# A change to a kernel

A Trainium2 kernel in raw Bass. Each change is traced through the code before it is run; then its result is given, and at the end why.

## The inputs

From the reference program:

~~~python
D_MODEL = 1024
BATCH = 1
SEQ = 256
DEPTH = 2
CHUNK = 64
N_MIXERS = 2
NORM_EPS = 1e-6
ATTN_HEADS = 16
ATTN_KV_HEADS = 4
ATTN_HEAD_DIM = 64
ATTN_GROUP = ATTN_HEADS // ATTN_KV_HEADS
ATTN_WINDOW = 128
WINDOW_CHUNKS = ATTN_WINDOW // CHUNK
ROPE_THETA = 10000.0
ATTN_IN_DIM = (ATTN_HEADS + 2 * ATTN_KV_HEADS) * ATTN_HEAD_DIM
HGRN_HEADS = 8
HGRN_KEY_DIM = D_MODEL // HGRN_HEADS
HGRN_VAL_DIM = D_MODEL // HGRN_HEADS
HGRN_IN_DIM = 4 * D_MODEL
PEER_HEADS = 8
PEER_N_KEYS = 128
PEER_N_EXPERTS = PEER_N_KEYS * PEER_N_KEYS
PEER_TOPK = 16
PEER_QUERY_DIM = 256
PEER_HALF = PEER_QUERY_DIM // 2
PEER_BLOCK = 128
N_ATTN_LAYERS = (DEPTH + N_MIXERS - 1) // N_MIXERS
N_HGRN_LAYERS = DEPTH // N_MIXERS
kernel_name = "hybrid_swa_hgrn2_peer_trunk"
_drawn_inputs = setup_inputs
def setup_inputs(seed: int = 0) -> dict:
    key = jax.random.key(seed)
    ks = jax.random.split(key, 16)
    f32 = jnp.float32
    nrm = lambda k, shape, scale: jax.random.normal(k, shape, f32) * scale
    return {
        'x': nrm(ks[0], (BATCH, SEQ, D_MODEL), 1.0),
        'mixer_norm': 1.0 + nrm(ks[1], (DEPTH, D_MODEL), 0.01),
        'attn_w_in': nrm(ks[2], (N_ATTN_LAYERS, D_MODEL, ATTN_IN_DIM), D_MODEL ** -0.5),
        'attn_sinks': nrm(ks[3], (N_ATTN_LAYERS, ATTN_HEADS), 0.5),
        'attn_w_out': nrm(ks[4], (N_ATTN_LAYERS, ATTN_HEADS * ATTN_HEAD_DIM, D_MODEL), (ATTN_HEADS * ATTN_HEAD_DIM) ** -0.5),
        'hgrn_w_in': nrm(ks[5], (N_HGRN_LAYERS, D_MODEL, HGRN_IN_DIM), D_MODEL ** -0.5),
        'hgrn_lb_raw': nrm(ks[6], (N_HGRN_LAYERS, HGRN_HEADS * HGRN_KEY_DIM), 0.5),
        'hgrn_out_norm': 1.0 + nrm(ks[7], (N_HGRN_LAYERS, HGRN_VAL_DIM), 0.01),
        'hgrn_w_out': nrm(ks[8], (N_HGRN_LAYERS, D_MODEL, D_MODEL), D_MODEL ** -0.5),
        'ffn_norm': 1.0 + nrm(ks[9], (DEPTH, D_MODEL), 0.01),
        'peer_w_q': nrm(ks[10], (DEPTH, D_MODEL, PEER_HEADS * PEER_QUERY_DIM), D_MODEL ** -0.5),
        'peer_sub_keys': nrm(ks[11], (DEPTH, PEER_HEADS, 2, PEER_N_KEYS, PEER_HALF), PEER_HALF ** -0.5),
        'peer_u': nrm(ks[12], (DEPTH, PEER_N_EXPERTS, D_MODEL), D_MODEL ** -0.5),
        'peer_v': nrm(ks[13], (DEPTH, PEER_N_EXPERTS, D_MODEL), D_MODEL ** -0.5),
        'final_norm': 1.0 + nrm(ks[14], (D_MODEL,), 0.01),
    }
def setup_inputs(seed=0):
    import zlib
    import numpy as np
    out = dict(_drawn_inputs(seed))
    spreads = {}
    factors = {'mixer_norm': 6.552,
     'attn_sinks': 8.0,
     'hgrn_out_norm': 42.442,
     'ffn_norm': 25.16,
     'peer_sub_keys': 2.669,
     'peer_u': 2.932,
     'final_norm': 33.047}
    for name, (base, spread) in spreads.items():
        noise = np.random.default_rng([zlib.crc32(name.encode()), seed]).standard_normal(out[name].shape)
        drawn = base * np.exp(spread * noise) if base else spread * noise
        out[name] = __import__('jax').numpy.asarray(drawn.astype(out[name].dtype))
    for name, factor in factors.items():
        out[name] = (out[name] * factor).astype(out[name].dtype)
    return out
~~~

## The kernel

This version passes the check below. Parts that the changes do not touch are left out, as marked.

~~~python
from contextlib import ExitStack
import numpy as np
import concourse.bass as bass
from concourse import mybir
F32 = mybir.dt.float32
U32 = mybir.dt.uint32
U8 = mybir.dt.uint8
ALU = mybir.AluOpType
ACT = mybir.ActivationFunctionType
AX = mybir.AxisListType.X
P = 128
TILES = 2
D = 1024
KT = D // P
EPS = 1e-6
HALF = 512
ITERS = 4
GQ, HD = 4, 64
QK = (GQ + 1) * HD
AW = (GQ + 2) * HD
# ... lines 21 to 25 left out
PH, KEYS, TOPK = 8, 128, 16
WIDE, NARROW, KEY_BITS = 4, 4, 7
# ... lines 28 to 51 left out
class Pair:
    def __init__(self, pe, copy, score, dve, exp):
        self.pe, self.copy, self.score, self.dve, self.exp = pe, copy, score, dve, exp
# ... lines 55 to 70 left out
class InOrder:
    def __init__(self, engine, done):
        self.engine, self.done, self.n = engine, done, 0
# ... lines 74 to 76 left out
    def mark(self, instruction):
        self.n += 1
        instruction.then_inc(self.done, 1)
    def hold(self):
        self.engine.wait_ge(self.done, self.n)
    def __call__(self, instruction):
        self.mark(instruction)
        self.hold()
def bands(ap, n):
    return ap.rearrange("p (n w) -> p n w", n=n)
# ... lines 87 to 113 left out
def last_use_of_place(load):
    return max(m for m in range(load) if UNIT_PLACE[m] == UNIT_PLACE[load])
def factors_before(tile, i):
    per = LEVELS + 1
# ... lines 118 to 124 stand in the diff
            return ctx.enter_context(nc.sbuf_tensor(name, shape, dtype))
        def ps(name, shape):
            return ctx.enter_context(nc.psum_tensor(name, shape, F32))
        def sem(name):
            return ctx.enter_context(nc.semaphore(name))
        ring = sb("ring", [P, RING * 2 * D])
        wmix = sb("wmix", [P, UNIT_HOMES + 1, 2 * D])
        wroute = sb("wroute", [P, ITERS, (KT + 1) * RHC * P])
        h = sb("h", [P, TILES, D])
# ... lines 134 to 141 stand in the diff
        lbr = sb("lbr", [P, 8])
        lbe = sb("lbe", [P, 8])
        lbp = sb("lbp", [P, 8])
        lb = sb("lb", [P, 8])
# ... lines 146 to 154 left out
        rstd = sb("rstd", [P, 1])
        warm = sb("warm", [P, 2])
        rroute = sb("rroute", [P, TILES])
# ... lines 158 to 194 left out
        vA = bands(part(ITERS * HD), ITERS)
        kA = bands(part(ITERS * CHUNK), ITERS)
        mx, mxs, nm, sink_d, sink_e, den, den_s, rden = (bands(part(2 * GQ), 2) for _ in range(8))
        cos_t, sin_t = bands(part(TILES * HD), TILES), bands(part(TILES * HD), TILES)
        amask = part(128 + 192)
        stash = bands(part(ITERS * AW), ITERS)
# ... lines 201 to 205 left out
        kq = bands(part(2 * 4 * P), 2)
        scT = part(2 * P)
        state = bands(part(ITERS * 2 * P), ITERS)
# ... lines 209 to 214 left out
        rot_head = part(2 * QK)
        rqk_head = bands(part(2 * 3 * P), 2)
        pT_head = part(2 * HALF)
        a_on_head = bands(part(GQ * HD), 2)
        qkT_b = part(3 * P)
        a_oT_head = bands(picks[:, 0], 2)
        part = cut(xTs[:, 0].rearrange("p k t -> p (k t)"))
        rot_slots = part(2 * QK)
        rqk_slots = part(3 * P)
        pT = xTs[:, 0].rearrange("p k t -> p (k t)")
        prob = xn[:, 1].rearrange("p (g s) -> p g s", g=GQ)
        a_oT_slots, a_on_slots = prob[:, 0:2, CHUNK:CHUNK + P], prob[:, 2:4, CHUNK:CHUNK + P]
        def rot(n):
            room = rot_head if n < ITERS else rot_slots
            return room[:, 0:QK], room[:, QK:2 * QK]
# ... lines 230 to 237 left out
        def in_fours(tile, k):
            return bands(xn[:, tile], HH)[:, :, k * P:(k + 1) * P]
# ... lines 240 to 255 left out
        acc = ps("acc", [P, D])
        y = ps("y", [P, D])
        rbank = ps("rbank", [P, HALF])
        ab = ps("ab", [P, 2, HALF])
# ... lines 260 to 266 stand in the diff
        whgrn_in = [sem(f"whgrn_in{k}") for k in range(UNIT_PLACES)]
        whgrn_out_in = sem("whgrn_out_in")
        wroute_in = [sem(f"wroute_in{k}") for k in range(ITERS)]
        slot_in = [sem(f"slot_in{k}") for k in range(RING)]
        out_done = sem("out_done")
        dve_done, act_done = sem("dve_done"), sem("act_done")
        h_ready, ss_ready, ims_ready, rstd_ready = sem("h_ready"), sem("ss_ready"), sem("ims_ready"), sem("rstd_ready")
        norm_done, gain0_in = sem("norm_done"), sem("gain0_in")
        xT_ps, xT_route, xT_mix = sem("xT_ps"), sem("xT_route"), sem("xT_mix")
        lb_zero, lb_exp, lb_ready = sem("lb_zero"), sem("lb_exp"), sem("lb_ready")
        zeros_ready, cleared, warm_ready = sem("zeros_ready"), sem("cleared"), sem("warm_ready")
        half_rows, half_square, half_out = sem("half_rows"), sem("half_square"), sem("half_out")
        dots_ready, diag_ready, slots_free = sem("dots_ready"), sem("diag_ready"), sem("slots_free")
        coef_ready, v_added = sem("coef_ready"), sem("v_added")
        y_half, h_half, first_eight_done = sem("y_half"), sem("h_half"), sem("first_eight_done")
        late_v = [sem("late_v0"), sem("late_v1")]
        a_stash, a_ahead = sem("a_stash"), sem("a_ahead")
        a_proj, a_v, a_rope, a_qkT_ps, a_qkT = sem("a_proj"), sem("a_v"), sem("a_rope"), sem("a_qkT_ps"), sem("a_qkT")
        a_score, a_nm, a_exp = sem("a_score"), sem("a_nm"), sem("a_exp")
        a_pT_ps, a_pT_act, a_pT_dve = sem("a_pT_ps"), sem("a_pT_act"), sem("a_pT_dve")
        a_o, a_on_ready, a_oT_ps, a_oT_ready = sem("a_o"), sem("a_on_ready"), sem("a_oT_ps"), sem("a_oT_ready")
        a_outproj = sem("a_outproj")
        h_proj, h_act, h_gs, h_odd = sem("h_proj"), sem("h_act"), sem("h_gs"), sem("h_odd")
        h_factors, h_score = sem("h_factors"), sem("h_score")
        h_decayed, h_decayedT_ps, h_decayedT = sem("h_decayed"), sem("h_decayedT_ps"), sem("h_decayedT")
        h_o, h_sq, h_ims, h_rstd = sem("h_o"), sem("h_sq"), sem("h_ims"), sem("h_rstd")
        h_on_ready, h_oT_ps, h_oT_ready = sem("h_on_ready"), sem("h_oT_ps"), sem("h_oT_ready")
        h_outproj, unit_moved = sem("h_outproj"), sem("unit_moved")
        r_proj, r_qT, r_score, r_top = sem("r_proj"), sem("r_qT"), sem("r_score"), sem("r_top")
        r_done, r_gate, g_shift, g_exp = sem("r_done"), sem("r_gate"), sem("g_shift"), sem("g_exp")
        ROPE = ((cos_t, cos), (sin_t, sin))
        EARLY = ((amask, masks_attn), (sink_t[:], sinks.to_broadcast([P, 4 * GQ])))
        LATE = ((lbr[:], lb_raw), (place[:].rearrange("p c a -> p (c a)"), place_in.to_broadcast([P, 2 * TOPK])), (hmask[:], masks_hgrn),
                (ogain[:], out_gain))
        def win0(g):
            return ring[:, g * AIN:(g + 1) * AIN]
# ... lines 303 to 314 left out
            return ring[:, k * 2 * D:k * 2 * D + D]
        def v_rows(k):
            return ring[:, k * 2 * D + D:(k + 1) * 2 * D]
        def own_tile(p):
# ... lines 319 to 324 stand in the diff
            return (ab[:, 0], ab[:, 1], cbank[:]) if g % 2 == 0 else (acc[:, 0:HALF], acc[:, HALF:D], rbank[:])
        def ahead_bank(g):
            return (acc[:, 0:HALF], acc[:, HALF:D], rbank[:], cbank[:])[g]
        def heads_of(u):
# ... lines 329 to 337 left out
        def bank_of(u, c):
            if u % UNITS == 0:
                return (rbank, cbank)[c][:, 0:P]
            if u % UNITS == 1:
                return ab[:, 0, c * P:(c + 1) * P]
# ... lines 343 to 347 left out
        def _(sp):
            def load_unit(x):
                place, (j, half) = UNIT_PLACE[x], unit_part(x)
                tile, i = x // 16, x // 4 % ITERS
                if x < UNIT_HOMES:
                    sp.wait_ge(a_outproj, ITERS + 1 + x)
                elif place < UNIT_HOMES:
                    sp.wait_ge(h_proj, last_use_of_place(x) + 1)
                elif place == MOVED_PLACE:
                    sp.wait_ge(r_score, CHUNKS + 4)
                else:
                    sp.wait_ge(r_score, CHUNKS + (6 if place < UNIT_HOMES + 2 else 5))
                sp.dma_start(unit_weights(place), hgrn_in[heads_at(tile, i) * 2 + j][:, half * 2 * D:(half + 1) * 2 * D]).then_inc(whgrn_in[place], 16)
            def load_hgrn_out(tile, i):
                n = tile * ITERS + i
                if n > 0:
                    sp.wait_ge(h_outproj, n)
                else:
                    sp.wait_ge(a_outproj, 2 * ITERS)
                sp.dma_start(bands(wmix[:, UNIT_HOMES], HH), hgrn_out[heads_at(tile, i)]).then_inc(whgrn_out_in, 16)
            def load_route(layer, pair):
                if layer and pair == 0:
                    sp.wait_ge(r_score, CHUNKS + 3)
                elif layer and pair == 1:
                    sp.wait_ge(unit_moved, MOVES)
                elif layer:
                    sp.wait_ge(h_proj, 18 if pair == 3 else 22)
                sp.dma_start(wroute[:, pair], route_w[layer * ITERS + pair]).then_inc(wroute_in[pair], 16)
            def hgrn_loads(p, q):
                tile = 1 - own_tile(p)
                for i in range(ITERS):
                    r = q - HEAD - HGRN_PERIOD * i
# ... lines 380 to 403 stand in the diff
            load_route(0, 1)
            load_route(0, 3)
            load_route(0, 2)
            for p in range(PHASES):
                for q in range(PER):
# ... lines 409 to 416 left out
                    if q in UNIT_LOADS.get(p, {}):
                        load_unit(UNIT_LOADS[p][q])
                    if p == 0:
                        if q == 103:
# ... lines 421 to 430 stand in the diff
        def _(pool):
            half_experts = experts.rearrange("e (h d) -> (e h) d", h=2)
            pool.memset(warm[:], 1.0).then_inc(warm_ready, 1)
            pool.memset(zeros, 0.0).then_inc(zeros_ready, 1)
            pool.wait_ge(xT_ps, 4)
# ... lines 436 to 461 left out
            for j in range(2):
# ... lines 463 to 465 left out
                ).then_inc(late_v[j], 16)
        @block.scalar
        def _(act):
            link = InOrder(act, act_done)
            def copy(to, of, scale=1.0):
                return act.activation(to, of, ACT.Copy, scale=scale)
            def norm_squares(k, tile, to=None):
                act.activation(xn[:, tile] if to is None else to, h[:, tile], ACT.Square, accum_out=ss[:]).then_inc(ss_ready, 1)
            def norm_sqrt(k, to):
                act.wait_ge(ims_ready, k + 1)
                act.activation(to, ims[:], ACT.Sqrt).then_inc(rstd_ready, 1)
# ... lines 477 to 479 left out
            def exps(n, w, source, to):
                g2 = n % 2
                act.wait_ge(a_nm, n + 1)
                for g in range(GQ):
                    act.activation(to(g), source(g), ACT.Exp, bias=nm[:, g2, g:g + 1], accum_out=den[:, g2, g:g + 1])
# ... lines 485 to 491 stand in the diff
                copy(qkT(g), banks0(g)[1][:, 0:3 * P]).then_inc(a_qkT, 1)
            def exp0(g):
                side = sm[:, g % 2 * HALF:(g % 2 + 1) * HALF]
                exps(g, P, lambda c: bands(side, GQ)[:, c], lambda c: bands(side, GQ)[:, c])
            def pT0(g):
                act.wait_ge(a_pT_ps, g + 1)
                copy(pT_head[:, g % 2 * HALF:(g % 2 + 1) * HALF], banks0(g)[1]).then_inc(a_pT_act, 1)
            def oT0(g):
                act.wait_ge(a_oT_ps, g + 1)
                copy(a_oT(g), bands(banks0(g)[2][:, 256:512], 2)).then_inc(a_oT_ready, 1)
            def stash_qkv(g):
                act.wait_ge(a_ahead, GROUP_AHEAD[g])
                copy(stash[:, g], ahead_bank(g)[:, 0:AW]).then_inc(a_stash, 1)
            def attention(i, r):
                n = ITERS + i
                if r == 13:
                    act.wait_ge(a_qkT_ps, n + 1)
                    copy(qkT(n), ab[:, 1, 0:3 * P]).then_inc(a_qkT, 1)
# ... lines 510 to 514 left out
                elif r == 24:
                    act.wait_ge(a_pT_ps, ITERS + 2 * i + 1)
                    copy(pT[:, 0:HALF], ab[:, 1]).then_inc(a_pT_act, 1)
                elif r == 32:
                    act.wait_ge(a_oT_ps, n + 1)
                    copy(a_oT(n), bands(ab[:, 0, 256:512], 2)).then_inc(a_oT_ready, 1)
            def hgrn(tile, i, r):
                n = tile * ITERS + i
                if r == 14:
# ... lines 524 to 526 left out
                    act.activation(bands(xn[:, tile], HH)[:, :, 0:2 * P], ab[:, :, 0:2 * P], ACT.Tanh, scale=0.5)
                    link(act.activation(gg(tile), ab[:, :, 3 * P:4 * P], ACT.Tanh, scale=0.5))
                    g = heads_at(tile, i)
                    for j in range(HH):
                        last = act.activation(pre[:, j * P:(j + 1) * P], tanh_f(tile)[:, j], ACT.Identity,
                                              scale=half_lb[:, g * 2 + j:g * 2 + j + 1], bias=mid_lb[:, g * 2 + j:g * 2 + j + 1])
                    link(last)
                    copy(hv(tile), ab[:, :, 2 * P:3 * P]).then_inc(h_act, 1)
                elif r == 25 and tile == 0:
                    act.wait_ge(h_decayedT_ps, i + 1)
                    copy(k_decayedT(tile), bands(cbank[:, 0:2 * P], HH)).then_inc(h_decayedT, 1)
                elif r == 27:
                    act.wait_ge(h_o, n + 1)
                    for j in range(HH):
                        last = act.activation(h_on(tile)[:, j], cbank[:, 256 + j * P:256 + (j + 1) * P], ACT.Square, scale=0.5,
                                              accum_out=hss[:, j:j + 1])
                    last.then_inc(h_sq, 1)
                    if tile == 0:
                        copy(state[:, i], cbank[:, 0:2 * P])
# ... lines 546 to 548 left out
                elif r == 32:
                    act.wait_ge(h_oT_ps, n + 1)
                    copy(h_oT(tile), bands(cbank[:, 0:2 * P], HH), scale=ogain4[:]).then_inc(h_oT_ready, 1)
            def route_copy(u, c):
                act.wait_ge(r_proj, chunk_of(u, c) + 1)
                if u % UNITS == 0:
                    copy(rqT[:, c], bank_of(u, c)).then_inc(r_qT, 1)
                elif u % UNITS == 1:
                    copy(rqT[:, 2:4], bands(ab[:, 0], RHC)[:, 2:4]).then_inc(r_qT, 1)
                else:
                    copy(rqT[:], bands(rbank[:], RHC)).then_inc(r_qT, 1)
            def route_exp(u):
                hs, tile = heads_of(u), own_tile(u // UNITS)
                act.wait_ge(g_shift, u + 1)
                act.activation(ge[:, hs], cvs[:, hs], ACT.Exp, scale=rroute[:, tile:tile + 1]).then_inc(g_exp, 1)
            def foreground(n):
# ... lines 565 to 569 left out
                if vector_row(n):
                    if vector_rows(n):
                        act.wait_ge(v_added, vector_rows(n))
                    copy(coef[:, k:k + 1], gate[:, q:q + 1], scale=gel[:, k:k + 1]).then_inc(coef_ready, 1)
                    return
                link(copy(coef[:, k:k + 1], gate[:, q:q + 1], scale=gel[:, k:k + 1]))
# ... lines 576 to 578 left out
                copy(diag[:, m % DIAGS], ident[:], scale=coef[:, k:k + 1]).then_inc(diag_ready, 1)
            def beside(p, q):
                tile = 1 - own_tile(p)
                if q == 2 and p:
                    act.wait_ge(h_ready, evacuations(p))
                    norm_squares(norm_at(p, 0), tile)
# ... lines 585 to 591 stand in the diff
                elif p == 0 and q == LAST_STASH:
                    stash_qkv(3)
                elif p == 0 and q == 2:
                    route_copy(1, 2)
# ... lines 596 to 600 left out
                for unit in range(2, UNITS):
                    if q == pair_plan(p, unit).copy:
# ... lines 603 to 612 left out
                if p == 1 and FIRST_MOVE <= q < FIRST_MOVE + MOVES:
# ... lines 614 to 616 left out
                    copy(mix[:, s], unit_weights(MOVED_PLACE)[:, s]).then_inc(unit_moved, 1)
                if q == MIXED + 2:
                    act.wait_ge(h_ready, evacuations(p) + 1)
                    norm_squares(norm_at(p, 1), tile)
                elif q == MIXED + 5:
                    norm_sqrt(norm_at(p, 1), rroute[:, tile:tile + 1])
# ... lines 623 to 625 left out
                elif q == MIXED + 5:
                    route_copy(u, 1)
                elif q == MIXED + 9:
                    route_copy(u + 1, 2)
# ... lines 630 to 643 stand in the diff
            exp0(0)
            qk0(1)
            v0(2)
            pT0(0)
# ... lines 648 to 661 left out
            norm_sqrt(1, rstd[:])
# ... lines 663 to 665 left out
            norm_sqrt(2, rroute[:, 0:1])
# ... lines 667 to 680 left out
            act.activation(mix[:, HALF:D], acc[:, HALF:D], ACT.Square, accum_out=ss2[:, 1:2]).then_inc(ss_ready, 1)
            norm_sqrt(norm_at(3, 1), rstd[:])
            act.wait_ge(rstd_ready, norm_at(3, 1) + 1)
            act.wait_ge(half_out, 1)
            link(copy(xn[:, 1, 0:HALF], xn[:, 1, 0:HALF], scale=rstd[:]))
            act.dma_start(out[1][:, 0:HALF], xn[:, 1, 0:HALF]).then_inc(out_done, 16)
        @block.vector
        def _(dve):
            link = InOrder(dve, dve_done)
            def norm_ims(k):
                dve.wait_ge(ss_ready, k + 1)
                link(dve.tensor_scalar(ms[:], ss[:], 1.0 / D, EPS, ALU.mult, ALU.add))
                dve.reciprocal(ims[:], ms[:]).then_inc(ims_ready, 1)
            def norm_scale(k, tile, by, sent):
# ... lines 695 to 700 stand in the diff
                dve.scalar_tensor_tensor(xn[:, tile], h[:, tile], by, xn[:, tile], ALU.mult, ALU.mult).then_inc(norm_done, 1)
            def norm_plain(k, tile):
                dve.wait_ge(rstd_ready, k + 1)
                dve.tensor_scalar(xn[:, tile], h[:, tile], rstd[:], None, ALU.mult).then_inc(norm_done, 1)
            def gained(k, side, row, half, source):
                dve.wait_ge(xT_ps, 2 * k + half + 1)
                ks = slice(4 * half, 4 * half + 4)
                dve.tensor_tensor(xTs[:, side, ks], source.rearrange("p (k t) -> p k t", k=4),
                                  gainT[:, row, ks].unsqueeze(2).broadcast_to([P, 4, P]), ALU.mult).then_inc(xT_mix if row < 2 else xT_route, 1)
            def add_up(tile, bank):
                dve.tensor_tensor(h[:, tile], h[:, tile], bank, ALU.add).then_inc(h_ready, 1)
            def rotate(n, tile, bank):
                if tile == 0:
                    dve.wait_ge(a_v, n + 1)
                else:
                    dve.wait_ge(a_ahead, len(AHEAD_PIECES))
                    dve.wait_ge(a_stash, n - ITERS + 1)
                rot_c, rot_s = rot(n)
# ... lines 719 to 727 stand in the diff
                dve.tensor_tensor(to[:, 0:QK], rot_c, rot_s, ALU.add)
                dve.tensor_tensor(to[:, QK:QK + HD], rot_c[:, QK - HD:QK], rot_s[:, QK - HD:QK], ALU.add).then_inc(a_rope, 1)
            def shifts(n, i, source):
                g2 = n % 2
                sink = sink_t[:, i * GQ:(i + 1) * GQ]
# ... lines 733 to 735 left out
                dve.tensor_scalar(nm[:, g2], mxs[:, g2], -1.0, None, ALU.mult).then_inc(a_nm, 1)
# ... lines 737 to 741 left out
            def weigh(n, bank):
                dve.wait_ge(a_o, n + 1)
                dve.tensor_tensor(a_on(n).rearrange("p c (h d) -> p c h d", h=2), bank[:, 0:GQ * HD].rearrange("p (c h d) -> p c h d", c=2, h=2),
                                  rden[:, n % 2].rearrange("p (c h) -> p c h", c=2).unsqueeze(3).broadcast_to([P, 2, 2, HD]),
                                  ALU.mult).then_inc(a_on_ready, 1)
            def rope0(g):
                rotate(g, 0, banks0(g)[0])
                rotated(g)
            def mask0(g):
                dve.wait_ge(a_score, g + 1)
                side = bands(sm[:, g % 2 * HALF:(g % 2 + 1) * HALF], GQ)
                for half in range(2):
                    last = dve.scalar_tensor_tensor(side[:, half:GQ:2], bands(banks0(g)[2 - half][:, 0:2 * P], 2), HD ** -0.5,
                                                    amask[:, 0:128].unsqueeze(1).broadcast_to([P, 2, P]), ALU.mult, ALU.add)
                link(last)
                shifts(g, g, side)
            def attention(i, r):
# ... lines 759 to 764 left out
                elif r == 17:
                    dve.wait_ge(a_score, n + 1)
                    for half, bank in ((0, ab[:, 1]), (1, cbank[:])):
                        last = dve.scalar_tensor_tensor(
                            prob[:, half:GQ:2, 2 * P - w:2 * P], bands(bank[:, 0:2 * w], 2),
                            HD ** -0.5, amask[:, 128:320].unsqueeze(1).broadcast_to([P, 2, w]), ALU.mult, ALU.add)
                    link.mark(last)
# ... lines 772 to 779 left out
                elif r == 29:
                    weigh(n, ab[:, 0])
            def needed(of, b):
                return bass.AP(tensor=of.tensor, offset=of.offset, ap=[list(of.ap[0]), [2 * P + b, 2], [2 * b, P // b], [1, b]])
            def produce(level):
                to = kq[:, level % 2]
                if level == 1:
                    dve.tensor_tensor(to[:, 2 * P:4 * P], hq, pre, ALU.mult).then_inc(h_factors, 1)
                else:
                    b = 1 << (level - 1)
                    dve.tensor_tensor(needed(to, b), needed(hkq, b), needed(sufpre, b), ALU.mult).then_inc(h_factors, 1)
# ... lines 791 to 804 left out
            def hgrn(tile, i, r):
                n = tile * ITERS + i
                if r == 15:
# ... lines 808 to 810 left out
                    dve.scalar_tensor_tensor(bands(hq, HH), tanh_q(tile), 1.0, ab[:, :, 0:P], ALU.add, ALU.mult).then_inc(h_factors, 1)
# ... lines 812 to 814 left out
                elif r == 16:
                    dve.scalar_tensor_tensor(gg(tile), gg(tile), 1.0, ab[:, :, 3 * P:4 * P], ALU.add, ALU.mult).then_inc(h_gs, 1)
# ... lines 817 to 821 left out
                elif r == 23:
                    link(consume(tile, i, 6))
                    if tile == 0:
                        dve.tensor_tensor(k_decayed(tile), bands(hk, HH), bands(suf, HH), ALU.mult).then_inc(h_decayed, 1)
                    else:
                        dve.tensor_tensor(kq[:, 0, 2 * P:4 * P], hq, pre, ALU.mult).then_inc(h_factors, 1)
# ... lines 828 to 833 left out
                elif r == 30:
# ... lines 835 to 837 left out
                    dve.tensor_tensor(h_on(tile), h_on(tile), gg(tile), ALU.mult).then_inc(h_on_ready, 1)
# ... lines 839 to 921 left out
            def compare(u):
                places(heads_of(u), slice(0, TOPK))
                cs, to, shape = grid_of(u)
                link.mark(dve.tensor_tensor(to, sid[:, cs].unsqueeze(2).broadcast_to(shape),
                                            cab[:, heads_of(u)].rearrange("p h c k -> p (h c) k").unsqueeze(3).broadcast_to(shape), ALU.bitwise_xor))
            def choose(u):
                hs = heads_of(u)
                p, count = u // UNITS, hs.stop - hs.start
                _, to, _ = grid_of(u)
# ... lines 931 to 939 left out
            def gates(u):
# ... lines 941 to 946 left out
                dve.tensor_tensor(gate[:, here].rearrange("p (h k) -> p h k", k=TOPK), ge[:, hs],
                                  ginv[:, hs].unsqueeze(2).broadcast_to([P, count, TOPK]), ALU.mult).then_inc(r_gate, count)
# ... lines 949 to 987 left out
            def foreground(n):
                tile, k = own_tile(n // PER), slot_of(n)
                dve.wait_ge(slot_in[k], 16 * (n // RING + 1))
                dve.tensor_tensor_reduce(out=u_rows(k), in0=u_rows(k), in1=xn[:, tile], scale=1.0, scalar=0.0,
                                         op0=ALU.mult, op1=ALU.add, accum_out=dots[:, n % TOPK:n % TOPK + 1]).then_inc(dots_ready, 1)
                if n and vector_row(n - 1):
                    add_row(n - 1)
            def add_row(n):
# ... lines 996 to 998 left out
                dve.scalar_tensor_tensor(h[:, tile], v_rows(k), coef[:, c:c + 1], h[:, tile], ALU.mult, ALU.add).then_inc(v_added, 1)
            def beside(p, q):
# ... lines 1001 to 1006 left out
                elif q == 3 and p:
                    norm_ims(norm_at(p, 0))
                elif q == 4 and p == 3:
                    norm_scale(norm_at(p, 0), tile, rstd[:], 4)
                elif q == 4 and p:
                    norm_plain(norm_at(p, 0), tile)
                elif q in (6, 7) and p in (1, 2):
                    gained(norm_at(p, 0), 0, 1, q - 6, ab[:, q - 6])
# ... lines 1015 to 1018 left out
                elif p == 0 and q == 87:
                    dve.wait_ge(lb_exp, 1)
                    link(dve.reciprocal(lbp[:], lbe[:]))
                    link(dve.tensor_tensor(lbe[:], lbe[:], lbp[:], ALU.mult))
                    link(dve.tensor_tensor(lb[:], lbe[:], lbe[:], ALU.subtract))
                    dve.tensor_scalar(half_lb[:], lb[:], -0.5, 0.5, ALU.mult, ALU.add)
                    dve.tensor_scalar(ogain4[:], ogain[:], 0.25, None, ALU.mult)
                    dve.tensor_scalar(mid_lb[:], lb[:], 0.5, 0.5, ALU.mult, ALU.add).then_inc(lb_ready, 1)
# ... lines 1027 to 1045 left out
                elif q == MIXED + 2:
                    gained(norm_at(p, 1), 1, 2 + (p + 1) // 2, 0, ab[:, 0])
                    gained(norm_at(p, 1), 1, 2 + (p + 1) // 2, 1, ab[:, 1])
                elif q == MIXED + 4:
                    norm_ims(norm_at(p, 1))
                elif q == MIXED + 5:
                    norm_scale(norm_at(p, 1), tile, rroute[:, tile:tile + 1], p + 1)
# ... lines 1053 to 1063 stand in the diff
            rope0(1)
            mask0(0)
            denominators(0)
            mask0(1)
            weigh(0, banks0(0)[2])
# ... lines 1069 to 1072 left out
            weigh(1, banks0(1)[2])
            denominators(2)
            mask0(3)
            weigh(2, banks0(2)[2])
            denominators(3)
            norm_ims(1)
            norm_plain(1, 1)
            weigh(3, banks0(3)[2])
# ... lines 1081 to 1084 left out
            gained(2, 1, 2, 0, ab[:, 0])
            gained(2, 1, 2, 1, ab[:, 1])
            norm_ims(2)
# ... lines 1088 to 1093 left out
            norm_scale_in_place(2, 0, rroute[:, 0:1])
# ... lines 1095 to 1106 left out
            dve.wait_ge(gain_kept, 1)
            dve.wait_ge(half_square, 1)
            link(dve.tensor_scalar(ms2[:, 0:1], ss2[:, 0:1], 1.0 / D, EPS, ALU.mult, ALU.add))
            dve.tensor_tensor(xn[:, 1, 0:HALF], acc[:, 0:HALF], mix[:, D:D + HALF], ALU.mult).then_inc(half_out, 1)
            dve.wait_ge(ss_ready, norm_at(3, 1) + 1)
            link(dve.scalar_tensor_tensor(ms2[:, 1:2], ss2[:, 1:2], 1.0 / D, ms2[:, 0:1], ALU.mult, ALU.add))
            dve.reciprocal(ims[:], ms2[:, 1:2]).then_inc(ims_ready, 1)
            dve.wait_ge(rstd_ready, norm_at(3, 1) + 1)
            dve.scalar_tensor_tensor(xn[:, 1, HALF:D], acc[:, HALF:D], rstd[:], mix[:, D + HALF:2 * D], ALU.mult, ALU.mult).then_inc(norm_done, 1)
        @block.tensor
        def _(pe):
            def transposes(of, half, to):
                for c in range(4):
                    at_ = (half * 4 + c) * P
                    last = nc.tensor.transpose(to[:, c * P:(c + 1) * P], of[:, at_:at_ + P], ident[:])
                last.then_inc(xT_ps, 1)
            def project_qkv(to, side, w, ks):
                for k in ks:
                    last = nc.tensor.matmul(to[:, 0:AW], xTs[:, side, k], w[:, k * AW:(k + 1) * AW], start=k == 0, stop=k == KT - 1)
                if ks[-1] == KT - 1:
# ... lines 1127 to 1140 left out
            def p0(g, part_):
                if g == 0:
                    pe.wait_ge(xT_mix, part_ + 1)
                    pe.wait_ge((wattn0_in[0], wattn0_rest)[part_], 16)
                elif part_ == 0:
                    pe.wait_ge(wattn0_in[g], 16)
                    if g >= 2:
                        pe.wait_ge(a_v, g - 1)
# ... lines 1149 to 1195 left out
            def attention(i, r):
# ... lines 1197 to 1213 left out
                elif r in (22, 23):
                    pe.wait_ge(a_exp, n + 1)
                    bank = (ab[:, 1], cbank)[r - 22]
                    for g in range(2 * (r - 22), 2 * (r - 22) + 2):
                        for b in range(2):
                            to = (g % 2 * 2 + b) * P
                            last = nc.tensor.transpose(bank[:, to:to + P], prob[:, g, b * P:(b + 1) * P], ident[:])
                    last.then_inc(a_pT_ps, 1)
                elif r in (27, 28):
                    pe.wait_ge(a_pT_act, n + 1)
                    pe.wait_ge(a_pT_dve, i + 1)
                    for g in range(2 * (r - 27), 2 * (r - 27) + 2):
                        to = ab[:, 0, g * HD:(g + 1) * HD]
# ... lines 1227 to 1276 left out
            def hgrn(tile, i, r):
# ... lines 1278 to 1287 left out
                elif r == 26:
# ... lines 1289 to 1295 left out
                    for j in range(HH):
                        own = slice(j * P, (j + 1) * P)
                        to = cbank[:, 256 + j * P:256 + (j + 1) * P]
# ... lines 1299 to 1322 left out
            def broadcast_gain(row):
                for k in range(KT):
                    last = nc.tensor.matmul(y[:, k * P:(k + 1) * P], ident[0:HD, row * KT + k:row * KT + k + 1].broadcast_to([HD, P]),
                                            gain_rows[:], start=True, stop=True, skip_group_check=True)
                last.then_inc(gain_ready, 1)
            def route_project(u, c, ks):
                if ks[0] == 0 and opens_chunk(u, c):
                    route_begin(u, c)
                for k in ks:
                    last = nc.tensor.matmul(bank_of(u, c), weights_of(u)[:, (k * RHC + c) * P:(k * RHC + c + 1) * P], xTs[:, 1, k],
                                            start=k == 0, stop=k == KT - 1)
                if ks[-1] == KT - 1 and closes_chunk(u, c):
# ... lines 1335 to 1348 left out
            def route_scores(u, cs):
                pe.wait_ge(r_qT, chunk_of(u, cs[0]) + 1)
                for c in cs:
                    last = nc.tensor.matmul(bank_of(u, c), rqT[:, c], weights_of(u)[:, (KT * RHC + c) * P:(KT * RHC + c + 1) * P], start=True, stop=True)
                last.then_inc(r_score, 1)
            def pair_projects(p, unit, q):
                slots = pair_plan(p, unit).pe
                if q in slots:
                    s, n = slots.index(q), len(slots)
                    first, end = s * RHC * KT // n, (s + 1) * RHC * KT // n
                    for c in range(first // KT, (end - 1) // KT + 1):
                        route_project(p * UNITS + unit, c, range(max(first - c * KT, 0), min(end - c * KT, KT)))
            def foreground(n):
# ... lines 1362 to 1367 left out
                if n >= PHASES * PER - 2:
                    pe.wait_ge(late_v[n - PHASES * PER + 2], 16)
                if n % PER == 0 and p:
                    pe.wait_ge(h_ready, evacuations(p))
                if n == 3 * PER + RESIDUAL:
                    pe.wait_ge(v_added, vector_rows(PHASES * PER))
                    for j in range(2):
                        nc.tensor.matmul(acc[:, j * HALF:(j + 1) * HALF], ident[:], h[:, 1, j * HALF:(j + 1) * HALF],
# ... lines 1376 to 1382 left out
            def beside(p, q):
                tile = 1 - own_tile(p)
                if p == 0 and q in (1, 2):
                    route_project(1, q + 1, range(KT))
                elif p == 0 and q == 3:
# ... lines 1388 to 1394 stand in the diff
                        pe.wait_ge(xT_mix, 2 * p + 4)
                for unit in range(2 if p == 0 else 3, UNITS):
                    pair_projects(p, unit, q)
                for unit in range(2, UNITS):
# ... lines 1399 to 1410 left out
                if q == MIXED + 2:
                    if p == 0:
                        pe.wait_ge(gain_in, 16)
                    broadcast_gain((p + 1) // 2)
                if q == MIXED + 1:
                    pe.wait_ge(h_ready, evacuations(p) + 1)
                    transposes(h[:, tile], 0, ab[:, 0])
                    transposes(h[:, tile], 1, ab[:, 1])
                elif q == MIXED + 3:
                    route_project(u, 0, range(KT))
                elif q == MIXED + 4:
                    route_project(u, 1, range(KT))
# ... lines 1423 to 1426 left out
                elif q in (MIXED + 7, MIXED + 8):
                    route_project(u + 1, q - MIXED - 5, range(KT))
                elif q == MIXED + 10:
                    route_scores(u + 1, (2, 3))
# ... lines 1431 to 1442 stand in the diff
            t0(0)
            p0(1, 1)
            s0(0)
            p0(2, 0)
# ... lines 1447 to 1453 left out
            ot(0, banks0(0)[2])
# ... lines 1455 to 1460 left out
            ot(1, banks0(1)[2])
# ... lines 1462 to 1465 left out
            ot(2, banks0(2)[2])
            pt0(3)
            out0(2, ((0, 0), (0, 1)))
# ... lines 1469 to 1475 stand in the diff
            pe.wait_ge(h_half, 1)
            transposes(h[:, 0], 0, ab[:, 0])
            pe.wait_ge(h_ready, 1)
            transposes(h[:, 0], 1, ab[:, 1])
# ... lines 1480 to 1493 left out
def shape_constants():
    pos = np.arange(TILES * P, dtype=np.float32)[:, None]
    freq = np.float32(10000.0) ** (-np.arange(0, HD, 2, dtype=np.float32) / np.float32(HD))
    angle = (pos * freq[None]).astype(np.float32)
    c, s = np.cos(angle), np.sin(angle)
    cos = np.concatenate([c, c], 1).reshape(TILES, P, HD).transpose(1, 0, 2)
    sin = np.concatenate([-s, s], 1).reshape(TILES, P, HD).transpose(1, 0, 2)
    attn = np.zeros((P, 320), np.float32)
# ... lines 1502 to 1504 left out
    s_, t_ = np.arange(P)[:, None], np.arange(P)[None, :]
    hgrn = [s_ == t_]
    for level in range(LEVELS - 1):
        b = 1 << level
        hgrn.append((s_ // (2 * b) == t_ // (2 * b)) & (s_ % (2 * b) < b) & (t_ % (2 * b) >= b))
    a = np.arange(TOPK)
# ... lines 1511 to 1517 stand in the diff
        return w.reshape(-1, P, w.shape[-1]).transpose(1, 0, 2)
    w = a["attn_w_in"][0]
    q, k, v = w[:, :1024], w[:, 1024:1280], w[:, 1280:]
    attn_in = np.stack([rows_by_partition(np.concatenate(
        [q[:, g * 256:(g + 1) * 256], k[:, g * 64:(g + 1) * 64], v[:, g * 64:(g + 1) * 64]], 1)).reshape(P, -1) for g in range(4)])
    attn_out = a["attn_w_out"][0].reshape(4, 2, P, D).transpose(0, 2, 1, 3).reshape(4, P, 2 * D)
    w = a["hgrn_w_in"][0].reshape(KT, P, 4, 8, P)
    hgrn_in = w.transpose(3, 1, 0, 2, 4).reshape(8, P, KT * HALF)
    hgrn_out = a["hgrn_w_out"][0].reshape(4, HH, P, D).transpose(0, 2, 1, 3)
    wq = a["peer_w_q"].reshape(2, KT, P, ITERS, RHC, P).transpose(0, 3, 2, 1, 4, 5).reshape(2 * ITERS, P, -1)
# ... lines 1528 to 1541 stand in the diff
    from concourse.bass_utils import run_bass_kernel_spmd
    arrays = {**lay_out({n: np.asarray(v) for n, v in inputs.items()}), **shape_constants()}
    arrays = {n: np.ascontiguousarray(v) for n, v in arrays.items()}
    nc = bacc.Bacc("TRN2", target_bir_lowering=False, num_devices=1, dynamic_dma_scratch_size=4096)
    args = [nc.dram_tensor(n, arrays[n].shape, mybir.dt.from_np(arrays[n].dtype), kind="ExternalInput").ap() for n in _ORDER]
    args.append(nc.dram_tensor("out", (TILES, P, D), F32, kind="ExternalOutput").ap())
    trunk(nc, *args)
    r = run_bass_kernel_spmd(nc, [arrays], core_ids=[0])
    return r.results[0]["out"].reshape(1, TILES * P, D)
~~~

## The check

Each version is built for the chip and then run in the instruction-level simulator with its race detector on. The run must end, and the outputs must be finite and agree with the reference within bounds. A version can fail by a data race, a semaphore race, a deadlock, NaN or inf, wrong values, a read of memory that it has not written, or a refusal by the build. The simulator fills memory that was never written with NaN and refuses most reads of bytes that still belong to an earlier tile.

## Change 1, to the kernel above

~~~diff
--- before.py
+++ after.py
@@ -118,7 +118,7 @@
     return i * per if tile == 0 else ITERS * per + i * (per + 1)
 def scores_before(tile, i):
     return (tile * ITERS + i) * (LEVELS + 1)
-def trunk(nc, x, cos, sin, masks_attn, masks_hgrn, ident_in, place_in, gains, mixer_gain, sinks, lb_raw, out_gain,
+def trunk(nc, x, cos, sin, masks_attn, masks_hgrn, ident_in, place_in, gains, sinks, lb_raw, out_gain,
           attn_in, attn_out, hgrn_in, hgrn_out, route_w, experts, out):
     with ExitStack() as ctx:
         def sb(name, shape, dtype=F32):
@@ -134,8 +134,8 @@
         xn = sb("xn", [P, TILES, D])
         xTs = sb("xTs", [P, 2, KT, P])
         gain_rows = sb("gain_rows", [HD, P])
-        gainT = sb("gainT", [P, 4, KT])
-        ident = sb("ident", [P, P])
+        ident_gain = sb("ident_gain", [P, P + 4 * KT])
+        ident, gainT = ident_gain[:, 0:P], bands(ident_gain[:, P:P + 4 * KT], 4)
         hmask = sb("hmask", [P, LEVELS, P], U8)
         place = sb("place", [P, 2, TOPK], U32)
         sink_t = sb("sink_t", [P, 4 * GQ])
@@ -260,7 +260,7 @@
         cbank = ps("cbank", [P, HALF])
         x0_in, x1_in, ident_sem = sem("x0_in"), sem("x1_in"), sem("ident_sem")
         rope_in, early_in, late_in = sem("rope_in"), sem("early_in"), sem("late_in")
-        gain_in, gainT_in, gain_ready, gain_kept = sem("gain_in"), sem("gainT_in"), sem("gain_ready"), sem("gain_kept")
+        gain_in, gain_ready, gain_kept = sem("gain_in"), sem("gain_ready"), sem("gain_kept")
         wattn0_in = [sem(f"wattn0_in{g}") for g in range(ITERS)]
         wattn0_rest = sem("wattn0_rest")
         wout0_in = [sem(f"wout0_in{g}") for g in range(ITERS)]
@@ -319,6 +319,8 @@
             return p % 2
         def norm_at(p, tail):
             return 2 * p + 2 + tail
+        def norms_done(p, tail):
+            return norm_at(p, tail)
         def evacuations(p):
             return 2 * p + 1
         def banks0(g):
@@ -380,24 +382,25 @@
                     if r == 37 and i < ITERS - 1:
                         load_hgrn_out(tile, i + 1)
             sp.dma_start(h[:, 0], x[0]).then_inc(x0_in, 16)
-            for to, of in ROPE:
-                sp.dma_start(to, of).then_inc(rope_in, 16)
             half = AIN // 2
             sp.dma_start(win0(0)[:, 0:half], attn_in[0][:, 0:half]).then_inc(wattn0_in[0], 16)
             sp.dma_start(win0(0)[:, half:AIN], attn_in[0][:, half:AIN]).then_inc(wattn0_rest, 16)
-            sp.wait_ge(x0_in, 16)
             sp.dma_start(win0(1), attn_in[1]).then_inc(wattn0_in[1], 16)
+            for to, of in ROPE:
+                sp.dma_start(to, of).then_inc(rope_in, 16)
+            for to, of in EARLY:
+                sp.dma_start(to, of).then_inc(early_in, 16)
+            sp.wait_ge(wattn0_in[0], 16)
+            sp.dma_start(win0(2), attn_in[2]).then_inc(wattn0_in[2], 16)
             sp.wait_ge(wattn0_rest, 16)
-            sp.dma_start(win0(2), attn_in[2]).then_inc(wattn0_in[2], 16)
-            sp.wait_ge(wattn0_in[1], 16)
             sp.dma_start(win0(3), attn_in[3]).then_inc(wattn0_in[3], 16)
             sp.dma_start(h[:, 1], x[1]).then_inc(x1_in, 16)
-            sp.wait_ge(wattn0_in[2], 16)
+            sp.wait_ge(wattn0_in[1], 16)
             for g in range(ITERS):
                 sp.dma_start(wout0(g), attn_out[g]).then_inc(wout0_in[g], 16)
             load_route(0, 0)
             sp.dma_start(gain_rows[:], gains).then_inc(gain_in, 16)
-            sp.wait_ge(xT_ps, 2)
+            sp.wait_ge(ss_ready, 1)
             sp.dma_start(xn[:, 0], gains[0:KT].rearrange("(o k) t -> o (k t)", o=1).to_broadcast([P, D])).then_inc(gain0_in, 16)
             for to, of in LATE:
                 sp.dma_start(to, of).then_inc(late_in, 16)
@@ -421,10 +424,10 @@
                             load_hgrn_out(0, 0)
                     elif p < 3:
                         hgrn_loads(p, q)
-                    if p == 3 and q == 5:
-                        sp.wait_ge(norm_done, norm_at(3, 0) + 1)
-                        sp.dma_start(out[0], xn[:, 0]).then_inc(out_done, 16)
-            sp.wait_ge(norm_done, norm_at(3, 1) + 1)
+            sp.wait_ge(late_v[1], 16)
+            sp.wait_ge(norm_done, norms_done(3, 0))
+            sp.dma_start(out[0], xn[:, 0]).then_inc(out_done, 16)
+            sp.wait_ge(norm_done, norms_done(3, 1))
             sp.dma_start(out[1][:, HALF:D], xn[:, 1, HALF:D]).then_inc(out_done, 16)
             sp.wait_ge(out_done, 16 * (TILES + 1))
         @block.gpsimd
@@ -485,7 +488,7 @@
                 act.activation(sink_e[:, g2], sink_d[:, g2], ACT.Exp).then_inc(a_exp, 1)
             def v0(g):
                 act.wait_ge(a_proj, g + 1)
-                copy(vA[:, g], banks0(g)[0][:, QK:AW]).then_inc(a_v, 1)
+                copy(vA[:, g], banks0(g)[0][:, QK:AW], scale=rroute[:, 0:1]).then_inc(a_v, 1)
             def qk0(g):
                 act.wait_ge(a_qkT_ps, g + 1)
                 copy(kA[:, g], banks0(g)[1][:, 2 * P + CHUNK:3 * P])
@@ -585,7 +588,7 @@
                 elif q == 3 and p:
                     norm_sqrt(norm_at(p, 0), rstd[:])
                 elif q == 6 and p == 3:
-                    act.wait_ge(norm_done, norm_at(3, 0) + 1)
+                    act.wait_ge(norm_done, norms_done(3, 0))
                     copy(mix[:, D:2 * D], y[:]).then_inc(gain_kept, 1)
                 elif p == 0 and q == 0:
                     stash_qkv(2)
@@ -630,14 +633,12 @@
                 for unit in range(2):
                     if q == HEAD_EXP[unit]:
                         route_exp(u + unit)
-            act.dma_start(ident[:], ident_in).then_inc(ident_sem, 16)
-            act.dma_start(gainT[:], mixer_gain).then_inc(gainT_in, 16)
-            for to, of in EARLY:
-                act.dma_start(to, of).then_inc(early_in, 16)
+            act.dma_start(ident_gain[:], ident_in).then_inc(ident_sem, 16)
             warm_table(0)
             act.wait_ge(x0_in, 16)
             norm_squares(0, 0)
-            norm_sqrt(0, rstd[:])
+            norm_sqrt(0, rroute[:, 0:1])
+            act.wait_ge(rstd_ready, 1)
             v0(0)
             qk0(0)
             v0(1)
@@ -695,6 +696,10 @@
                 dve.wait_ge(gain_ready, sent)
                 dve.wait_ge(rstd_ready, k + 1)
                 dve.scalar_tensor_tensor(xn[:, tile], h[:, tile], by, y[:], ALU.mult, ALU.mult).then_inc(norm_done, 1)
+            def rows_scaled(to, of, scale, by):
+                return dve.scalar_tensor_tensor(to, of, scale, by, ALU.mult, ALU.mult)
+            def rows_as_are(to, of, scale, by):
+                return dve.tensor_tensor(to, of, by, ALU.mult)
             def norm_scale_in_place(k, tile, by):
                 dve.wait_ge(gain0_in, 16)
                 dve.wait_ge(rstd_ready, k + 1)
@@ -719,9 +724,10 @@
                 qk = bands(bank[:, 0:QK], GQ + 1)
                 heads = [P, GQ + 1, HD // 2]
                 c, sn = cos_t[:, tile].unsqueeze(1), sin_t[:, tile].unsqueeze(1)
-                dve.tensor_tensor(bands(rot_c, GQ + 1), qk, c.broadcast_to([P, GQ + 1, HD]), ALU.mult)
-                dve.tensor_tensor(bands(rot_s, GQ + 1)[:, :, 0:32], qk[:, :, 32:64], sn[:, :, 0:32].broadcast_to(heads), ALU.mult)
-                link.mark(dve.tensor_tensor(bands(rot_s, GQ + 1)[:, :, 32:64], qk[:, :, 0:32], sn[:, :, 32:64].broadcast_to(heads), ALU.mult))
+                turn, scale = rows_as_are if tile else rows_scaled, rroute[:, 0:1]
+                turn(bands(rot_c, GQ + 1), qk, scale, c.broadcast_to([P, GQ + 1, HD]))
+                turn(bands(rot_s, GQ + 1)[:, :, 0:32], qk[:, :, 32:64], scale, sn[:, :, 0:32].broadcast_to(heads))
+                link.mark(turn(bands(rot_s, GQ + 1)[:, :, 32:64], qk[:, :, 0:32], scale, sn[:, :, 32:64].broadcast_to(heads)))
             def rotated(n):
                 to, (rot_c, rot_s) = rqk(n), rot(n)
                 link.hold()
@@ -1053,11 +1059,10 @@
                 for unit in range(2):
                     if q in HEAD_DVE[unit]:
                         route_head((p + 1) * UNITS + unit, HEAD_DVE[unit].index(q))
-            norm_ims(0)
-            norm_plain(0, 0)
-            dve.wait_ge(gainT_in, 16)
+            dve.wait_ge(ident_sem, 16)
             gained(0, 0, 0, 0, ab[:, 0])
             gained(0, 0, 0, 1, ab[:, 1])
+            norm_ims(0)
             dve.wait_ge(rope_in, 16 * len(ROPE))
             rope0(0)
             dve.wait_ge(early_in, 16 * len(EARLY))
@@ -1388,7 +1393,7 @@
                     route_scores(1, (2, 3))
                 if p in (1, 2):
                     if q == 5:
-                        pe.wait_ge(norm_done, norm_at(p, 0) + 1)
+                        pe.wait_ge(norm_done, norms_done(p, 0))
                     if q in (5, 6):
                         transposes(xn[:, tile], q - 5, ab[:, q - 5])
                     elif q == HEAD:
@@ -1431,12 +1436,12 @@
                 if q >= PER - 8:
                     pair_projects(p + 1, 2, q)
             pe.wait_ge(zeros_ready, 1)
-            for _ in range(4):
+            for _ in range(2):
                 nc.tensor.matmul(rbank[:], zeros[:, 0:P], zeros[:, 0:HALF], start=True, stop=True)
             pe.wait_ge(ident_sem, 16)
-            pe.wait_ge(norm_done, 1)
-            transposes(xn[:, 0], 0, ab[:, 0])
-            transposes(xn[:, 0], 1, ab[:, 1])
+            pe.wait_ge(x0_in, 16)
+            transposes(h[:, 0], 0, ab[:, 0])
+            transposes(h[:, 0], 1, ab[:, 1])
             p0(0, 0)
             p0(0, 1)
             p0(1, 0)
@@ -1469,7 +1474,7 @@
             o0(3)
             out0(2, ((1, 0), (1, 1)))
             ot(3, banks0(3)[2])
-            pe.wait_ge(norm_done, 2)
+            pe.wait_ge(norm_done, 1)
             transposes(xn[:, 1], 0, acc[:, 0:HALF])
             transposes(xn[:, 1], 1, acc[:, HALF:D])
             out0(3, ((0, 0), (1, 0), (0, 1), (1, 1)))
@@ -1511,7 +1516,7 @@
     return {
         "cos": np.ascontiguousarray(cos, np.float32), "sin": np.ascontiguousarray(sin, np.float32),
         "masks_attn": attn, "masks_hgrn": np.ascontiguousarray(np.stack(hgrn, 1).astype(np.uint8)),
-        "ident_in": np.eye(P, dtype=np.float32), "place_in": (np.stack([np.where(a < WIDE, a * TOPK, WIDE * (TOPK - NARROW) + a * NARROW), a]) << KEY_BITS).astype(np.uint32).reshape(1, -1),
+        "place_in": (np.stack([np.where(a < WIDE, a * TOPK, WIDE * (TOPK - NARROW) + a * NARROW), a]) << KEY_BITS).astype(np.uint32).reshape(1, -1),
     }
 def lay_out(a):
     def rows_by_partition(w):
@@ -1528,14 +1533,14 @@
     keys = a["peer_sub_keys"].reshape(2, ITERS, RHC, KEYS, P).transpose(0, 1, 4, 2, 3).reshape(2 * ITERS, P, -1)
     return {
         "x": a["x"].reshape(TILES, P, D),
-        "mixer_gain": np.concatenate([a["mixer_norm"], a["ffn_norm"]]).reshape(4, KT, P).transpose(2, 0, 1),
+        "ident_in": np.concatenate([np.eye(P, dtype=np.float32), np.concatenate([a["mixer_norm"], a["ffn_norm"]]).reshape(4 * KT, P).T], 1),
         "gains": np.concatenate([a["ffn_norm"].reshape(-1, P), a["final_norm"].reshape(-1, P), np.zeros((HD - 3 * KT, P), np.float32)]),
         "sinks": a["attn_sinks"], "lb_raw": a["hgrn_lb_raw"][0].reshape(8, P).T, "out_gain": a["hgrn_out_norm"].reshape(P, 1),
         "attn_in": attn_in, "attn_out": attn_out, "hgrn_in": hgrn_in, "hgrn_out": hgrn_out,
         "route_w": np.concatenate([wq, keys], 2),
         "experts": np.concatenate([a["peer_u"], a["peer_v"]], 2).reshape(2 * EXPERTS, 2 * D),
     }
-_ORDER = ["x", "cos", "sin", "masks_attn", "masks_hgrn", "ident_in", "place_in", "gains", "mixer_gain", "sinks", "lb_raw", "out_gain",
+_ORDER = ["x", "cos", "sin", "masks_attn", "masks_hgrn", "ident_in", "place_in", "gains", "sinks", "lb_raw", "out_gain",
           "attn_in", "attn_out", "hgrn_in", "hgrn_out", "route_w", "experts"]
 def kernel(**inputs):
     import concourse.bacc as bacc
~~~

### Trace

**Step 1, the diff in order.**
- `trunk` and `_ORDER` lose `mixer_gain`.
- `ident` and `gainT` become views of one `ident_gain` tensor, [128, 160].
- `gainT_in` goes.
- `norms_done(p, tail)` returns `norm_at(p, tail)`.
- SP start: ROPE and EARLY are reordered, the pacing waits change, and the `xT_ps` 2 wait becomes `ss_ready` 1.
- The store of `out[0]` moves behind the loop and a `late_v[1]` wait.
- `v0` gains `scale=rroute[:, 0:1]`; ACT's `norm_done` wait changes.
- ACT start: one DMA for `ident_gain`; `norm_sqrt(0)` now writes `rroute[:, 0:1]`, followed by a `rstd_ready` wait.
- DVE: new helpers `rows_scaled` and `rows_as_are`, used in `rotate`; `norm_plain(0, 0)` is removed and `norm_ims(0)` moves after the two `gained` calls.
- PE: the `norm_done` waits change, two warm matmuls instead of four, and transposes of `h[:, 0]`.
- Host: `ident_in` carries identity and gains.

**Step 2, the packed constant.** The host array is 128 by 128 identity beside `(4,1024).reshape(32,128).T`, which is 128 by 32, so 160 columns. Column 128 + 8*row + k holds gain `row` at feature k*128 + p. `bands(..., 4)` gives [P, 4, 8], so `gainT[:, row, k]` reads exactly that. The old form, `reshape(4, KT, P).transpose(2, 0, 1)`, held the same value. All parts are float32. `ident[:]` and `ident[0:HD, a:b]` slice a 2-D view, and its partition step is still one row of the tensor. The name `ident_in` is now supplied by `lay_out` and no longer by `shape_constants`, so every `_ORDER` name exists. Order and count match the signature: both drop the item after `gains`.

**Step 3, who waits for those bytes.** The DMA adds 16 to `ident_sem`. PE waits for 16 before its transposes, and DVE has `dve.wait_ge(ident_sem, 16)` before the first `gained`. No printed line still uses `gainT_in`.

**Step 4, is the mathematics kept?** Tile 0 is now projected from raw x times gain. The projection has `xTs[:, side, k]` stationary, so its output has tokens on partitions, and 1/rms is one factor per output row. V takes it in `v0`. Q and K take it in all three products of `rotate`, whose sum is linear in the bank. Both halves of `rot_s` and the whole of `rot_c` are scaled once. Nothing else printed consumes the tile 0 projection. For tile 1, `rotate` picks `rows_as_are`, and `norm_plain(1, 1)` still normalises before its transposes. No factor is doubled or missing.

**Step 5, operands.** `scalar_tensor_tensor(to, of, scale, by, mult, mult)` has one PSUM tensor input, a [P, 1] SBUF scalar and one SBUF tensor. The Trainium skill's PSUM page allows one PSUM tensor input and does not count pointer scalars. Shapes are [P, 5, 64] or [P, 5, 32] on all sides. The tuple assignment parses as the conditional, then `rroute[:, 0:1]`. Both helpers return the instruction, so `link.mark` works. A pointer scale on ACT Copy already occurs with `ogain4[:]`.

**Step 6, is `rroute` written before it is read?** ACT runs squares, `ss_ready` becomes 1, DVE `norm_ims(0)` raises `ims_ready` to 1, and the Sqrt writes `rroute` and raises `rstd_ready` to 1. ACT then waits for 1 before `v0(0)`. DVE `rope0(0)` waits `a_v` >= 1, raised by `v0(0)` after that wait. The later overwrite by `norm_sqrt(2, rroute[:, 0:1])` waits `ims_ready` 3. That increment comes from `norm_ims(2)`, behind all four head rotations, each closed by `link.hold`. ACT's own reads in `v0(0)` to `v0(3)` raise `a_v`, for which these rotations wait, so `ims_ready` 3 covers them too. The reuse holds.

PE transposes need `ident_sem` and `x0_in`, behind the `zeros_ready` wait. `gained(0, ...)` half 0 waits `xT_ps` 1 and half 1 waits 2; these give `xT_mix` 1 and 2. `p0(0, 0)` overwrites `ab[:, 0]` only after `xT_mix` 1, when its reader has finished. `norm_ims(0)` then needs `ss_ready` 1 from ACT, which waits for x. No loop forms.

**Step 8, `norm_done` arithmetic.** Norm 0 no longer counts. `norm_plain(1, 1)` gives 1, and PE waits 1. Norms 2 and 3 should bring 2 and 3. In phase 1, `norm_at(1, 0)` = 4 and the count after it is 4. In phase 2 it is 6, and for `norm_at(3, 0)` it is 8. The final instruction gives 9, and SP waits `norms_done(3, 1)` = 9. The printed waits in PE, ACT and SP all changed. The body of `norm_scale_in_place` raises `norm_done` by 1, consistent with the old numbering.

**Step 9, `xn[:, 0]`.** ACT's square writes it as scratch with the `ss_ready` increment attached. SP waits for 1, then writes the broadcast gains. The former PE read of `xn[:, 0]` is gone, since the transposes now read `h[:, 0]`. So the weaker wait covers the remaining predecessor. `h[:, 0]` is next changed when DVE adds the halves of `y` to it, each behind PE's output projection of that half, which comes after its transposes.

**Step 10, what else did `xT_ps` 2 protect?** It also stood before LATE and `load_route(0, 1..3)`. `ss_ready` 1 no longer implies that the warm matmuls have read `zeros`. Does `zeros` lie inside `wroute` or another of those targets? Its definition is left out. LATE writes tensors of its own. The printed lines show no overlap, so this stays an open point.

**Step 11, SP start.** `rope_in` and `early_in` are each waited for at the full 32. Weight pieces have their own semaphores: `wattn0_in[0]` and `wattn0_rest` at 16, and one per g after that. `win0(g)` ranges of 3072 columns are disjoint. The changed waits among them only pace loads. Two fewer warm matmuls leave nothing unwritten, because later uses of `rbank` begin with start.

**Step 12, the moved store.** `late_v[1]` reaches 16 from Pool's last gather, which waits on nothing SP does after its loop. `xn[:, 0]` is final after q = 4 of phase 3; printed later writes go to `xn[:, 1]` and `mix`. The three stores still sum to `out_done` 48. Part of ACT's tail is left out, but the printed squares land in `mix`.

**Step 13, weighing.** No printed line yields a fault. The riskiest new access is the read of `rroute[:, 0:1]` on both engines, closed by `act.wait_ge(rstd_ready, 1)` and the `a_v` wait in `rotate`. The doubt left is the unseen home of `zeros`, which would show as a data race. The forecast is a pass.

Verdict before the run: it passes the check (chance of passing: 83 in 100).

### Result

The version passed the check. It also gave the right result on a Trainium2 chip.

## Why change 1 passed

A near version failed with a data race:

~~~text
RaceCondition: Single-core race (core 0)
WRITE(xn) without proper synchronization with prior op WRITE(xn) which is Activation instruction #3, but this WRITE is only synchronized with Activation instructions through #0. The current op is SDMA packets on HWDGE queue of SP (qSPDynamicHW) engines 0,1,2,3,4,5,6,7,8,9,10,11,12,13,14,15 (#17 on engine 0).
Prior Instruction I-2254 : ACT Activation wait:S[x0_in]>=16 out=[dt.float32@xn_set:[[2048, 128], [1, 1024]], dt.float32@ss_set:[[1, 128], [1, 1]]] in=[dt.float32@h_set:[[2048, 128], [1, 1024]], 0, 1, 0] func=ActivationFunctionType.Square  update:S[ss_ready]++1
[cut]
~~~

From that version to this one:

~~~diff
--- before.py
+++ after.py
@@ -401,5 +401,5 @@
             load_route(0, 0)
             sp.dma_start(gain_rows[:], gains).then_inc(gain_in, 16)
-            sp.wait_ge(xT_ps, 2)
+            sp.wait_ge(ss_ready, 1)
             sp.dma_start(xn[:, 0], gains[0:KT].rearrange("(o k) t -> o (k t)", o=1).to_broadcast([P, D])).then_inc(gain0_in, 16)
             for to, of in LATE:
~~~

The easiest place to break was `xn[:, 0]` at the start. `norm_squares(0, 0)` writes it as scratch, and then SP's `dma_start` writes the broadcast gains into it.

In the passing kernel `sp.wait_ge(xT_ps, 2)` was enough. PE transposed `xn[:, 0]` after `norm_done` 1, which came from `norm_plain(0, 0)`, behind `rstd_ready`, `ims_ready` and `ss_ready`. So `xT_ps` 2 implied that the Square had ended.

The change cuts that chain. PE now transposes `h[:, 0]` after `ident_sem` and `x0_in`, so `xT_ps` 2 says nothing about ACT's Square. The near version kept that wait. Its message names the pair: the SP queue's WRITE(xn) against the ACT Square I-2254, with SP "only synchronized with Activation instructions through #0".

`sp.wait_ge(ss_ready, 1)` waits on the increment attached to that Square. The message shows that increment on I-2254 itself, and the Trainium skill's PSUM page says that an increment attached to an engine instruction fires at its completion. PE no longer reads `xn[:, 0]` at the start, so no other printed access needs the old wait.

The new 1/rms reads hold too: `act.wait_ge(rstd_ready, 1)` precedes `v0(0)`, and `rotate` waits `a_v`.

The trace in hindsight. Step 9 decided it: it tied the increment on the Square to SP's wait. Its words "the weaker wait" are false. In this version `xT_ps` 2 does not imply `ss_ready` 1, so the old wait would have been a race, as the near version shows; the trace never said so.

Step 10 left the home of `zeros` open; the pass shows no race there in the simulator. Steps 6 and 12 rested partly on left-out lines: `rope0(3)` and `v0(3)`, and Pool's gathers with the phase 3 guards. The result bears those out. The counts 8, 9, 32 and 48 recount correctly. Step 1 says that EARLY was reordered in SP's start; the diff moves it there from ACT's queue.

To carry over. When a change removes a dependence, such as PE reading raw `h` in place of the normalised `xn`, recheck each wait on that engine's semaphore that also covered another engine's write through the old chain.
